# A change to a kernel

A Trainium2 kernel in raw Bass. Each change is traced through the code before it is run; then its result is given, and at the end why.

## The inputs

From the reference program:

~~~python
D_MODEL = 1024
BATCH = 1
SEQ = 512
DEPTH = 1
HEAD_DIM = 64
MIX_WIDTH = D_MODEL
ATTN_WIDTH = MIX_WIDTH // 2
ATTN_Q_HEADS = ATTN_WIDTH // HEAD_DIM
ATTN_KV_HEADS = 2
KV_WIDTH = ATTN_KV_HEADS * HEAD_DIM
WINDOW = 128
ATTN_BLOCK = 128
RWKV_WIDTH = MIX_WIDTH // 4
RWKV_HEADS = RWKV_WIDTH // HEAD_DIM
DECAY_LORA = 64
ICLR_LORA = 64
RWKV_LN_EPS = 64e-5
GLA_VAL_WIDTH = MIX_WIDTH // 4
GLA_HEADS = 4
GLA_VAL_DIM = GLA_VAL_WIDTH // GLA_HEADS
GLA_KEY_WIDTH = GLA_VAL_WIDTH // 2
GLA_KEY_DIM = GLA_KEY_WIDTH // GLA_HEADS
GLA_GATE_LORA = 16
GLA_GATE_NORMALIZER = 16.0
GLA_CHUNK = 64
IN_SPLITS = (ATTN_WIDTH, KV_WIDTH, KV_WIDTH, ATTN_WIDTH,
             3 * RWKV_WIDTH, RWKV_WIDTH,
             GLA_KEY_WIDTH, GLA_KEY_WIDTH, GLA_VAL_WIDTH, GLA_VAL_WIDTH)
IN_WIDTH = 2 * ATTN_WIDTH + 2 * KV_WIDTH + 4 * RWKV_WIDTH + 2 * GLA_KEY_WIDTH + 2 * GLA_VAL_WIDTH
NORM_EPS = 1e-6
DEPTH_2 = 2
N_META = 16
BLOCK_Q = 128
ROPE_THETA = 10000.0
RMS_EPS = 1e-6
def setup_inputs(seed=0):
    out = dict(first_inputs(seed))
    for name, value in second_inputs(seed + 1).items():
        if name != "x":
            out[name + "_2"] = value
    return out
def setup_inputs(seed=0):
    import zlib
    import numpy as np
    out = dict(_drawn_inputs(seed))
    spreads = {}
    factors = {'attn_sinks': 4.357,
     'rwkv_mu_w': 8.0,
     'rwkv_a0': 4.001,
     'rwkv_k_k': 5.165,
     'rwkv_k_a': 2.887,
     'rwkv_ln_w': 3.394,
     'rwkv_ln_b': 4.687,
     'gla_gk_b': 3.448,
     'gla_norm_w': 3.373,
     'da_lambda_q1_2': 8.0,
     'da_subln_2': 3.265,
     'dsa_norm_2': 4.327,
     'dsa_idx_k_norm_2': 5.623,
     'ffn_norm_2': 2.877,
     'ffn_conv_b_2': 2.923}
    for name, (base, spread) in spreads.items():
        noise = np.random.default_rng([zlib.crc32(name.encode()), seed]).standard_normal(out[name].shape)
        drawn = base * np.exp(spread * noise) if base else spread * noise
        out[name] = __import__('jax').numpy.asarray(drawn.astype(out[name].dtype))
    for name, factor in factors.items():
        out[name] = (out[name] * factor).astype(out[name].dtype)
    return out
~~~

## The kernel

This version passes the check below. Parts that the changes do not touch are left out, as marked.

~~~python
import math
from contextlib import ExitStack
import numpy as np
from concourse import mybir
P = 128
D = 1024
KT = D // P
T1 = 512
META = 16
T2 = T1 + META
HALF = T2 // 2
KEEP = META - 4
# ... lines 13 to 36 left out
N_OUT = 8
N_DA = 24
# ... lines 39 to 45 left out
S_DA = S_OUT1 + N_OUT
S_DAO = S_DA + N_DA
# ... lines 48 to 54 left out
def build(nc, ins, out_t):
# ... lines 56 to 78 left out
    psum = ctx.enter_context(nc.psum_tensor("banks", [P, 8, 512], F32))
    h = sb("h", [P, KT, T2])
    cols = sb("cols", [P, NCOL])
    ident = sb("ident", [P, P])
    ones = sb("ones", [P, P])
# ... lines 84 to 303 left out
    names = """once_dve once_pe once_act r_sums r_pointwise r_inputs r_norm_pe r_norm_dve r_norm_act slot_used params_in x_in consts_in meta_in out_stored dve_step act_step
        c_in c_silu x_in_2 cond_in ada_copied ada_cols lora_in gate_in gate_used norm_sq norm_sum norm_var norm_std hn_ready shift_diff lora_scaled
# ... lines 306 to 316 left out
    S = {n: sem(n) for n in names}
# ... lines 318 to 354 left out
    OUT_BANKS = (2, 6, 1, 5, 3, 7, 0, 4)
# ... lines 356 to 386 left out
    def idx_step(g, k):
        if g not in IDX_AT:
            return None
        first, end = IDX_AT[g]
        every = KT // (end - first)
        return first + k // every if k % every == 1 else None
    def idx_bank(u, c):
        n = IDX_UNITS[u][0]
        return psum[0:TILES[n][1], 6 + c, 0:keys(n) - META]
    def idx_relu(u, c):
        n = IDX_UNITS[u][0]
        return prob_more[0:TILES[n][1], u % 2 * 2 + c, 0:keys(n) - META]
    def turned(j):
        return psum[:, 6 + (j + 1) % 2, :]
    def turned_last():
        return psum[:, 5, 0:P].rearrange("p (j t) -> p j t", j=8)
    DA_UNITS = [(hd, n) for hd in range(8) for n in range(4)]
    DA_LAST = 16
    DA_UNITS.insert(DA_LAST, (None, 4))
    DA_ITEMS = [0, 1, 2, 3, None, 4, 5, 6, 7]
    DA_ENDS = {DA_UNITS.index((hd, 3) if hd is not None else (None, 4)): hd for hd in DA_ITEMS}
    DA_N = len(DA_UNITS)
    def item_bank(hd):
        return 6 + DA_ITEMS.index(hd) % 2
    def unit_cols(hd):
        first = DA_UNITS.index((hd, 0))
        return slice(first, first + 4)
    DSA_UNITS = [(p, n) for p in range(8) for n in range(4)]
    DSA_UNITS[16:16] = [(None, 0), (None, 1)]
    LAST_AT = [v for v, (p, n) in enumerate(DSA_UNITS) if p is None]
    def values_done(v):
        return DA_N + v + 1 + sum(x <= v for x in LAST_AT)
    def outputs_done(v):
        return len(DA_ITEMS) + v + 1 + sum(x <= v for x in LAST_AT)
    HIGH_UNITS = {(None, 1): (0, 4), **{(p, 3): (p, p + 1) for p in range(4, 7)}}
    def hn_base(v):
        return KT * (v + 1)
    POOL_SLOTS = (S_DA + 2, *range(S_DSA + 3, S_DSAO + 2))
    def split_of(n):
        if n in POOL_SLOTS:
            return S["w_split_p"], POOL_SLOTS.index(n) + 1
        return S["w_split_d"], n - S_SPLIT + 1 - sum(m < n for m in POOL_SLOTS)
    def split_at(n):
        if n == S_DA + 2:
            return w_third[:, 0, :], w_third[:, 1, :]
        if n == N_SLOTS - 1:
            return hn_hi_flat[:, 0:KT * P], hn_lo_flat[:, 0:KT * P]
        return w_hi[:, (n - S_DA) % SPLIT, :], w_lo[:, (n - S_DA) % SPLIT, :]
    END = (slice(META, META + T1 // 2), slice(META + T1 // 2, T2))
    def tokens(v):
        return slice((0, KEEP, META)[max(0, v - 4)], T2)
    def square_sum(v):
        return prob1(0) if v == 2 else u_c[:, 0, :]
    def square(v, k):
        if k == 0:
            return square_sum(v)
# ... lines 443 to 449 stand in the diff
            pe.wait_ge(*split_of(n))
            return [w.rearrange("p (k m) -> p k m", k=KT) for w in split_at(n)]
        ALL = ((0, HALF), (HALF, T2))
        KEPT = ((KEEP, KEEP + HALF_K), (KEEP + HALF_K, T2))
        OUTPUT = ((META, T2),)
        def both(g, w, x, j, k, first, last, parts=ALL):
            for a, (lo, hi) in enumerate(parts):
                o = psum[:, 2 * (g % 3) + a, 0:hi - lo]
                mm(o, w[0][:, j, :], x[0][:, k, lo:hi], start=first, stop=False)
                mm(o, w[0][:, j, :], x[1][:, k, lo:hi], start=False, stop=False)
                ins_ = mm(o, w[1][:, j, :], x[0][:, k, lo:hi], start=False, stop=last)
            return ins_
        def norm_sum(v, parts=ALL):
            pe.wait_ge(S["sq_used"], (KT - 1) * (v - 1))
            for a, (lo, hi) in enumerate(parts):
                last = mm(psum[:, 6 + a, 0:hi - lo], ones[:, :], square_sum(v)[:, lo:hi], start=True, stop=True)
            last.then_inc(S["norm_sum"], 1)
        def project(s0, groups, v, free, after=None, parts=ALL, between=None):
            for g in groups:
                w = slot(s0 + g)
                free(g)
                for k in range(KT):
                    if g == 0:
                        pe.wait_ge(S["hn_ready"], hn_base(v) + k + 1)
                    last = both(g, w, (hn_hi, hn_lo), k, k, k == 0, k == KT - 1, parts)
                    if k == KT - 1:
                        last.then_inc(S["slot_used"], 1)
                    if between:
                        between(g, k)
                if g == 0:
                    norm_sum(v, parts)
                if after:
                    after(g)
        def v_transpose(j, base):
            pe.wait_ge(S["v_ch"], base + j + 1)
            if j >= 1:
                pe.wait_ge(S["v_tok"], base + j)
            for n, w in TILES:
                dst = psum[:, 6, n * P:(n + 1) * P] if n < 4 else psum[0:16, 7, 0:P]
                last = nc.tensor.transpose(dst, vch[:, j % 2, n * P:n * P + w], ident[:, :])
            last.then_inc(S["v_tr"], 1)
        def dsa_attention():
            def scores(v):
                p, n = DSA_UNITS[v]
                if v >= 2:
                    pe.wait_ge(S["a_max"], DA_N + 2 * (v - 1))
                if p is None:
                    for a in range(2):
                        for g in range(4):
                            last = mm(psum[32 * g:32 * g + 32, 2 * (v % 2) + a, 0:HALF], qlast[:, 4 * n + g, :],
                                      kz[:, 4 * n + g, a * HALF:(a + 1) * HALF], start=True, stop=True)
                else:
                    for c in range(2):
                        r = slice(64 * c, 64 * c + 64)
                        last = mm(psum[:, 2 * (v % 2) + c, 0:keys(n)], qs[r, p, n * P:(n + 1) * P], kz[r, p, 0:keys(n)], start=True, stop=True)
                last.then_inc(S["a_sc"], 1)
            def transposes(v):
                p, n = DSA_UNITS[v]
                pe.wait_ge(S["a_prob"], DA_N + v + 1)
                pe.wait_ge(S["a_pt"], DA_N + v)
                if p is None:
                    for j, (_, kj) in enumerate(TILES):
                        last = nc.tensor.transpose(psum[0:kj, 4 + j // 4, j % 4 * P:(j % 4 + 1) * P], dsa_prob(v, 0)[:, j * P:j * P + kj], ident[:, :])
                else:
                    for c in range(2):
                        for j in range(n + 1):
                            last = nc.tensor.transpose(psum[:, 4 + c, j * P:(j + 1) * P], dsa_prob(v, c)[:, j * P:(j + 1) * P], ident[:, :])
                last.then_inc(S["a_tr"], 1)
            def values(v):
                p, n = DSA_UNITS[v]
                if v == 0:
                    pe.wait_ge(S["v_tok"], 16)
                pe.wait_ge(S["a_pt"], DA_N + v + 1)
                if v >= 2:
                    pe.wait_ge(S["a_o"], outputs_done(v - 2))
                if p is None:
                    for j, (_, kj) in enumerate(TILES):
                        for g in range(4):
                            e = (4 * n + g) * P
                            last = mm(psum[32 * g:32 * g + 32, 6 + v % 2, 0:P], pt2[0:kj, v % 2, j // 4, j % 4 * P + 32 * g:j % 4 * P + 32 * g + 32],
                                      vtok[0:kj, j, e:e + P], start=j == 0, stop=j == 4)
                else:
                    for j in range(n + 1):
                        for c in range(2):
                            e = p * P + 64 * c
                            last = mm(psum[64 * c:64 * c + 64, 6 + v % 2, 0:P], vtok[:, j, e:e + 64], pt2[:, v % 2, c, j * P:(j + 1) * P],
                                      start=j == 0, stop=j == n)
                last.then_inc(S["a_pv"], 1)
            def turn_last(v):
# ... lines 539 to 546 stand in the diff
                if v - 3 in LAST_AT:
                    turn_last(v - 3)
                if v >= 2:
                    values(v - 2)
                if v < N:
                    transposes(v)
        def da_attention():
            def scores(v):
                hd, n = DA_UNITS[v]
                if v in (DA_LAST, DA_LAST + 1):
                    pe.wait_ge(S["a_exp"], 2 * v)
                elif v >= 2:
                    pe.wait_ge(S["a_exp"], 2 * (v - 1))
                if hd is None:
                    for a in range(2):
                        for par in range(2):
                            for g in range(4):
                                for c in range(2):
                                    r = slice(64 * c, 64 * c + 64)
                                    mm(psum[32 * g:32 * g + 32, 2 * c + a, 0:HALF], da_qlast[r, 2 * g + par, :],
                                       kz[r, 2 * g + par, a * HALF:(a + 1) * HALF], start=par == 0, stop=par == 1 and a == 0)
                    for c in range(2):
                        last = mm(psum[:, 2 * c + 1, 4 * P - HALF:HALF], eye16b[0:16, :], causalb[0:16, 0:16], start=False, stop=True)
                else:
                    for c in range(2):
                        r = slice(64 * c, 64 * c + 64)
                        mm(psum[:, 2 * (v % 2) + c, 0:keys(n)], qs[r, hd, n * P:(n + 1) * P], kz[r, hd, 0:keys(n)], start=True, stop=False)
                    for c in range(2):
                        last = mm(psum[:, 2 * (v % 2) + c, n * P:(n + 1) * P], identb[:, :], causalb[:, :], start=False, stop=True)
                last.then_inc(S["a_sc"], 1)
            def transposes(v):
                hd, n = DA_UNITS[v]
                pe.wait_ge(S["a_prob"], v + 1)
                if v in (DA_LAST, DA_LAST + 1):
                    pe.wait_ge(S["a_pt"], v)
                elif v >= 2:
                    pe.wait_ge(S["a_pt"], v - 1)
                for j in range(n + 1):
                    kj = TILES[j][1]
                    o = psum[:, 4 + v % 2, j * P:(j + 1) * P] if j < 4 else psum[0:16, 5, 0:P]
                    last = nc.tensor.transpose(o, prob(v, 0)[:, j * P:j * P + kj], ident[:, :])
                last.then_inc(S["a_tr"], 1)
            def values(v):
                hd, n = DA_UNITS[v]
                pe.wait_ge(S["a_pt"], v + 1)
                item = DA_ITEMS.index(hd)
                if n in (0, 4) and item >= 2:
                    pe.wait_ge(S["a_o"], item - 1)
                if hd is None:
                    for j, (_, kj) in enumerate(TILES):
                        for g in range(4):
                            r = slice(32 * g, 32 * g + 32)
                            w = pt[:, v % 2, j * P + 32 * g:j * P + 32 * g + 32] if j < 4 else pt_last[0:16, r]
                            last = mm(psum[r, item_bank(hd), 0:2 * P], w, vtok[0:kj, j, 2 * g * P:2 * (g + 1) * P], start=j == 0, stop=j == 4)
                else:
                    for j in range(n + 1):
                        last = mm(psum[:, item_bank(hd), n * P:(n + 1) * P], pt[:, v % 2, j * P:(j + 1) * P], vtok[:, j, hd * P:(hd + 1) * P],
                                  start=j == 0, stop=j == n)
                last.then_inc(S["a_pv"], 1)
            for v in range(3):
                scores(v)
            for v in range(DA_N + 1):
                if v + 3 < DA_N:
                    scores(v + 3)
# ... lines 611 to 614 left out
        def output_transposes(j):
# ... lines 616 to 620 left out
            for n in range(4):
                last = nc.tensor.transpose(turned(j)[:, n * P:(n + 1) * P], otok[:, n, j * P:(j + 1) * P], ident[:, :])
            last.then_inc(S["hd_tr"], 1)
        def da_output():
            pe.wait_ge(S["hd_done"], 1)
            pe.wait_ge(S["a_pt"], DA_N)
            nc.tensor.transpose(psum[:, 5, 0:P], otok[:, 4, 0:P], ident[:, :]).then_inc(S["o_last_tr"], 1)
# ... lines 628 to 637 left out
                        last.then_inc(S["slot_used"], 1)
                if k + 2 < KT:
                    output_transposes(k + 2)
        def residual(s0, base, first_free, parts=ALL, first=0):
            for g in range(first, KT):
                w = slot(s0 + g)
                if g >= 3:
                    pe.wait_ge(S["res_done"], base + g - 2)
                else:
                    first_free(g)
                for k in range(KT):
                    if g == 0:
                        pe.wait_ge(S["o_split"], base // 2 + k + 1)
                    last = both(g, w, (o_hi, o_lo), k, k, k == 0, k == KT - 1, parts)
                last.then_inc(S["slot_used"], 1)
        def residual_read(g, base):
            pe.wait_ge(S["res_done"], base + (7, 8, 6)[g])
        def ffn(i, v, s_up, s_down, base, up_parts=ALL, down_parts=ALL):
            def free(g):
                if g < 3:
                    residual_read(g, base - 8)
                else:
                    pe.wait_ge(S["u_evac"], N_UP * i + g - 2)
            project(s_up, range(N_UP), v, free, parts=up_parts)
            n = s_down
            for g in range(KT - i):
                if g >= 3:
                    pe.wait_ge(S["res_done"], base + g - 2)
                else:
                    pe.wait_ge(S["u_evac"], N_UP * (i + 1))
                for part in range(3):
                    w = slot(n)
                    for k in range(8 * part, min(8 * part + 8, FT)):
                        if g == 0:
                            pe.wait_ge(S["a_ready"], FT * i + k + 1)
                        last = both(g, w, (a_hi, a_lo), k % 8, k, k == 0, k == FT - 1, down_parts)
                    last.then_inc(S["slot_used"], 1)
                    n += 1
        pe.wait_ge(S["once_dve"], 1)
        mm(psum[:, 0, 0:2], ones[:, :], stat2[:, 0:2], start=True, stop=True).then_inc(S["once_pe"], 1)
        pe.wait_ge(S["once_act"], 1)
        def da_free(g):
            g -= 3
            if g < 0:
                return
            if g < 16:
                pe.wait_ge(S["rope_read"], g // 2 + 1)
            else:
                pe.wait_ge(S["v_ch"], g - 16 + 1)
        def da_after(g):
            if g > 16:
                v_transpose(g - 17, 0)
        first_two = [slot(S_DA), slot(S_DA + 1)]
        for k in range(KT):
            pe.wait_ge(S["hn_ready"], hn_base(2) + k + 1)
            for g in range(2):
                last = both(g, first_two[g], (hn_hi, hn_lo), k, k, k == 0, k == KT - 1)
# ... lines 695 to 702 stand in the diff
        pe.wait_ge(S["once_dve"], 2)
        da_attention()
        da_output()
        def da_o_free(g):
            pe.wait_ge(S["a_pt"], DA_N)
        residual(S_DAO, 0, da_o_free, first=2)
        ffn(0, 3, S_UP0, S_DOWN0, 8)
        def dsa_free(g):
            if g < 3:
                residual_read(g, 8)
                return
            g -= 3
            if g < G_WI:
                pe.wait_ge(S["once_dve"], 3)
            elif g == G_WI:
                pe.wait_ge(S["once_dve"], 5)
            elif g < G_Q:
                pe.wait_ge(S["rope_read"], 8 + (g - G_QI) // 2 + 1)
            elif g < G_V:
                pe.wait_ge(S["rope_read"], 10 + (g - G_Q) // 2 + 1)
            else:
                pe.wait_ge(S["v_ch"], 8 + g - G_V + 1)
        def index_key_sums():
            pe.wait_ge(S["once_act"], 2)
            pe.wait_ge(S["norm_var"], 5)
            for a in range(2):
                last = mm(psum[:, 6 + a, 0:HALF], ones[:, :], prob1(0)[:, a * HALF:(a + 1) * HALF], start=True, stop=True)
            last.then_inc(S["once_pe"], 1)
        def index_weights_turned():
            pe.wait_ge(S["once_dve"], 5)
            for n, w in TILES[1:]:
                last = nc.tensor.transpose(psum[0:w, 6, (n - 1) * P:n * P], wch[:, n * P:n * P + w], ident[:, :])
            last.then_inc(S["once_pe"], 1)
        def index_scores(g, k):
            u = idx_step(g, k)
            if u is None:
                return
            if u:
                pe.wait_ge(S["i_relu"], 2 * u)
            else:
                for b in range(2):
                    pe.wait_ge(scattered[b], 128 * 5)
                pe.wait_ge(S["once_dve"], 7)
            n, p = IDX_UNITS[u]
            for c in range(2):
                r = slice(64 * c, 64 * c + 64)
                last = mm(idx_bank(u, c), qi_sb[r, p, n * P:n * P + TILES[n][1]], ki2[r, META:keys(n)], start=True, stop=True)
            last.then_inc(S["i_sc"], 1)
        def dsa_after(g):
            if g == 1:
                index_key_sums()
            if g == 3:
                index_weights_turned()
# ... lines 756 to 761 stand in the diff
        pe.wait_ge(S["q_last"], 1)
        dsa_attention()
        def dsa_o_free(g):
            pe.wait_ge(S["a_max"], DA_N + 2 * len(DSA_UNITS))
            pe.wait_ge(S["a_pt"], DA_N + len(DSA_UNITS))
        residual(S_DSAO, 16, dsa_o_free, KEPT)
        ffn(1, 5, S_UP1, S_DOWN1, 24, KEPT, OUTPUT)
        def last_sum(a):
            pe.wait_ge(S["sq_used"], (KT - 1) * 5 + a)
            mm(psum[:, 6 + a, 0:T1 // 2], ones[:, :], square_sum(6)[:, END[a]], start=True, stop=True).then_inc(S["norm_sum"], 1)
        pe.wait_ge(S["res_done"], 24 + KT - 3)
        w = []
        for a in range(2):
            o = psum[:, 2 * ((KT - 1) % 3) + a, 0:T1 // 2]
            for k in range(FT):
                if a == 0 and k % 8 == 0:
                    w.append(slot(N_SLOTS - 3 + k // 8))
                mm(o, w[k // 8][0][:, k % 8, :], a_hi[:, k, END[a]], start=k == 0, stop=False)
                mm(o, w[k // 8][0][:, k % 8, :], a_lo[:, k, END[a]], start=False, stop=False)
                last = mm(o, w[k // 8][1][:, k % 8, :], a_hi[:, k, END[a]], start=False, stop=k == FT - 1)
                if a == 1 and k == 3:
                    last_sum(0)
            last.then_inc(S["slot_used"], 1)
        last_sum(1)
    def pool_block2(pool):
        g = nc.gpsimd
        def weight_rest(n):
            pool.wait_ge(S["w_hi_done"], n - S_SPLIT + 1)
            hi, lo = split_at(n)
            g.tensor_tensor(lo, raw[:, (n - S_DA) % RAW, :], hi.bitcast(F32), ALU.subtract).then_inc(S["w_split_p"], 1)
        def output_rests(base):
            for k in range(KT):
                pool.wait_ge(S["o_hi"], base + k + 1)
                g.tensor_tensor(o_lo[:, k, :], oT[:, k, :], o_hi[:, k, :].bitcast(F32), ALU.subtract).then_inc(S["o_split"], 1)
        weight_rest(POOL_SLOTS[0])
        pool.wait_ge(S["norm_var"], 3)
        g.memset(da_qlast, 0.0).then_inc(S["zeroed"], 1)
        pool.wait_ge(S["norm_var"], 5)
        g.memset(qlast, 0.0).then_inc(S["zeroed"], 1)
        for n in POOL_SLOTS[1:]:
            weight_rest(n)
        output_rests(8)
    def weight_high(act, n):
        if n >= N_SLOTS:
            return
        if n < S_DA:
            act.wait_ge(S["slot_used"], n - SPLIT + 1 if n >= S_SPLIT + SPLIT else S_IN1)
            act.wait_ge(*ring_loaded(n))
            nc.scalar.activation(ring_hi(n), ring_slot(n), ACT.Copy).then_inc(S["w_hi_done"], 1)
            return
        act.wait_ge(S["slot_used"], S_DA if n == S_DA + 2 else S_DOWN1 if n == N_SLOTS - 1 else max(S_DA, n - SPLIT + 1))
        j = n - S_DA
        act.wait_ge(raw_loaded[j % RAW], 16 * (j // RAW + 1))
        nc.scalar.activation(split_at(n)[0], raw[:, j % RAW, :], ACT.Copy).then_inc(S["w_hi_done"], 1)
    def act_block2(act):
        A = nc.scalar.activation
# ... lines 818 to 821 left out
        A(stat2[:, 6:7], ones[:, 0:1], ACT.Sqrt)
# ... lines 823 to 833 left out
        def norm_root(v):
            act.wait_ge(S["norm_var"], v + 1)
# ... lines 836 to 967 left out
        for i in range(8):
            if i:
                ahead(S_DA + 2 * i)
            if i:
                scatter(i - 1, (i - 1) % 4, to_plain_q if i <= 4 else to_k)
            ahead(S_DA + 2 * i + 1)
# ... lines 974 to 976 left out
        for g in range(16, N_DA):
            ahead(S_DA + g)
# ... lines 979 to 1008 left out
        A(stat2[:, 6:7], ones[:, 0:1], ACT.Sqrt)
# ... lines 1010 to 1014 left out
        for a in range(2):
            act.wait_ge(S["res_done"], 24 + KT + a)
            A(square(6, KT - 1)[:, END[a]], h[:, KT - 1, END[a]], ACT.Square).then_inc(S["norm_sq"], 1)
            if a == 0:
                act.wait_ge(S["norm_var"], 7)
                A(rs[:, END[0]], rs[:, END[0]], ACT.Sqrt).then_inc(S["norm_std"], 1)
        act.wait_ge(S["norm_var"], 8)
# ... lines 1022 to 1025 left out
    def vector_block2(ve, st):
        V = nc.vector
        def weight_low(n):
# ... lines 1029 to 1032 left out
            V.tensor_tensor(lo, raw[:, (n - S_DA) % RAW, :], hi.bitcast(F32), ALU.subtract).then_inc(S["w_split_d"], 1)
# ... lines 1034 to 1044 left out
        def norm_scale(v, between=None):
            ve.wait_ge(S["norm_sum"], v + 1)
            r = rs[:, tokens(v)]
            if v < 5:
                V.tensor_scalar(halves(r), psum[:, 6:8, 0:HALF], 1.0 / D, EPS, ALU.mult, ALU.add).then_inc(S["norm_var"], 1)
            elif v == 5:
                V.tensor_scalar(halves(r), psum[:, 6:8, 0:HALF_K], 1.0 / D, EPS, ALU.mult, ALU.add).then_inc(S["norm_var"], 1)
            else:
                V.tensor_scalar(r, psum[:, 6, 0:T1], 1.0 / D, EPS, ALU.mult, ALU.add).then_inc(S["norm_var"], 1)
# ... lines 1054 to 1294 left out
        weight_low(S_DA)
        ve.wait_ge(S["norm_sum"], 2)
        V.tensor_scalar(rs[:, 0:T1], bank(1), 1.0 / D, 1e-6, ALU.mult, ALU.add).then_inc(S["norm_var"], 1)
        weight_low(S_DA + 1)
# ... lines 1299 to 1313 left out
        norm_scale(2, S_DA + 3)
# ... lines 1315 to 1317 left out
        for i in range(8):
            if i == 4:
                tables_times(-8.0)
            rope(i, S_DA, 2 * i)
        values(S_DA, 16, 0, True)
# ... lines 1323 to 1418 left out
        def last_variance(a):
            ve.wait_ge(S["norm_sum"], 7 + a)
            V.tensor_scalar(rs[:, END[a]], psum[:, 6 + a, 0:T1 // 2], 1.0 / D, EPS, ALU.mult, ALU.add).then_inc(S["norm_var"], 1)
# ... lines 1422 to 1444 left out
    def _(sp):
# ... lines 1446 to 1467 left out
        sp.dma_start(ident[:, :], ins["ident"]).then_inc(S["tables_in"], 16)
# ... lines 1469 to 1475 left out
            sp.dma_start(dst, ins[name]).then_inc(S["consts_in"], 16)
        for n in range(S_IN1 + 10, S_DA):
            refill(n)
            j = n - S_IN1 - 20
            if 0 <= j < N_GATE:
                if j:
                    sp.wait_ge(S["gate_used"], j)
                sp.dma_start(gate_w, ins["gate_w"][j]).then_inc(S["gate_in"], 16)
        SCATTER_AFTER = {S_DSA + 10 + 2 * (i - 8): i for i in range(8, 18)}
        def dsa_scatter(i):
            sp.wait_ge(S["rope_done"], i + 1)
            for r in range(4):
                m = 4 * ((i - 8) % 2 if i < 10 else (i - 10) % 4) + r
                dst = (qi_sb if i < 10 else qs if i < 14 else kz)[:, m // 2, :]
                for half, src in enumerate((rope_t(i, 0), rope_t(i, 3))):
                    at = 64 * (m % 2) + 32 * half
                    sp.dma_start(dst[at:at + 32], src[32 * r:32 * r + 32, :]).then_inc(scattered[i % 2], 16)
        sp.wait_ge(S["hn_ready"], 3 * KT)
        for r in range(RAW):
            sp.dma_start(raw[:, r, :], ins["weights"][S_DA + r]).then_inc(raw_loaded[r], 16)
        for j in range(RAW, N_SLOTS - S_DA):
            sp.wait_ge(*split_of(S_DA + j - RAW))
            sp.dma_start(raw[:, j % RAW, :], ins["weights"][S_DA + j]).then_inc(raw_loaded[j % RAW], 16)
            if S_DA + j in SCATTER_AFTER:
                dsa_scatter(SCATTER_AFTER[S_DA + j])
        def store(a, k, end):
            sp.wait_ge(S["final_done"], (KT + 1) * a + 1 + end)
            sp.dma_start(out_t[:, k:end, END[a].start - META:END[a].stop - META], h[:, k:end, END[a]]).then_inc(S["out_stored"], 16)
        for a in range(2):
            for k in range(0, KT, 4 - 2 * a):
                store(a, k, k + 4 - 2 * a)
        sp.wait_ge(S["out_stored"], 16 * 6)
    @block.tensor
    def _(pe):
        mm = nc.tensor.matmul
        def slot(n):
            pe.wait_ge(*ring_loaded(n))
            return ring_slot(n).rearrange("p (k m) -> p k m", k=KT)
        def split_slot(n):
            pe.wait_ge(*split_of(n))
            return [w(n).rearrange("p (k m) -> p k m", k=KT) for w in (ring_hi, ring_lo)]
        def three(out, w, k, x_hi, x_lo, start, stop):
            mm(out, w[0][:, k, :], x_hi, start=start, stop=False)
            mm(out, w[0][:, k, :], x_lo, start=False, stop=False)
            return mm(out, w[1][:, k, :], x_hi, start=False, stop=stop)
        def norm_sums1():
            for k in range(KT):
                pe.wait_ge(S["norm_sq"], k + 1)
                last = mm(bank(1), ones[:, :], hn1[:, k, 0:T1], start=k == 0, stop=k == KT - 1)
            last.then_inc(S["norm_sum"], 1)
        pe.wait_ge(S["zero_cols"], 1)
        norm_sums1()
        def ada_columns(q):
            pe.wait_ge(S["ada_copied"], q + 1)
            for j in range(4):
                last = mm(psum[:, (6, 7, 3, 2)[q], j:j + 1], ada_row[:, q, j * P:(j + 1) * P], ones[:, 0:1], start=True, stop=True)
# ... lines 1532 to 1537 stand in the diff
                r = slice(32 * (k % 4), 32 * (k % 4) + 32)
                at = 4 * (q % 2)
                last = mm(psum[r, 2 + q, :], c_pad[:, k, :], ring[:, at:at + 4, k * P:(k + 1) * P], start=k < 4, stop=k >= 4)
            last.then_inc(S["slot_used"], 4)
            if q:
                ada_columns(q - 1)
        ada_columns(3)
        def free_bank(n):
            if n == ALONE or n == ALONE + 1:
                pe.wait_ge(S["in1_evac"], n - 4)
            elif n > ALONE:
                pe.wait_ge(S["in1_evac"], n - 1)
            elif n >= 8:
                pe.wait_ge(S["in1_evac"], n - 7)
        def in1(item, g, between=None):
            w = split_slot(S_IN1 + g)
            free_bank(item)
            for k in range(KT):
                if g == 1:
                    pe.wait_ge(S["hn_ready"], KT + k + 1)
                last = three(in_bank(item), w, k, h1_hi(k), h1_lo(k), k == 0, k == KT - 1)
                if k == KT - 1:
                    last.then_inc(S["slot_used"], 1)
                if between:
                    between(k)
        w = slot(S_IN1)
        for k in range(KT):
            pe.wait_ge(S["hn_ready"], k + 1)
            last = mm(bank(0), w[:, k, :], h1[:, k, 1:T1 + 1], start=k == 0, stop=False)
        last.then_inc(S["slot_used"], 1)
        pe.wait_ge(S["shift_diff"], KT)
        pe.wait_ge(S["lora_scaled"], KT)
        for k in range(KT):
            last = mm(bank(0), loraW[:, k, :], zb_d(k), start=False, stop=k == KT - 1)
        last.then_inc(S["lora_done"], 1)
        for g in range(1, 8):
            in1(g, g)
        pe.wait_ge(S["in1_evac"], 2)
        pe.wait_ge(S["c_in"], 32)
        for j in range(5):
            free_bank(8 + j)
            mm(bank((8 + j) % 8), lora2[:, j, :], (low if j < 4 else glow), start=True, stop=True).then_inc(S["lora_done"], 1)
        for g in range(8, 12):
            in1(g + 5, g)
        def v1_transposes():
            pe.wait_ge(S["in1_evac"], ALONE - 1)
            pe.wait_ge(S["tables_in"], 32)
            for t in range(4):
                last = nc.tensor.transpose(psum[:, 7, t * P:(t + 1) * P], v1[:, t * P:(t + 1) * P], ident[:, :])
            last.then_inc(S["v1_trans"], 1)
        v1_transposes()
        units = [(n, g) for n in range(4) for g in range(4)]
        def s1_scores(u):
            n, g = units[u]
            lo = max(0, n - 1) * P
            w = (n + 1) * P - lo
            if u >= 2:
# ... lines 1595 to 1601 left out
        def s1_transposes(u):
# ... lines 1603 to 1607 left out
            for s in range(2):
                for b in range(blocks):
                    j = s * blocks + b
                    last = nc.tensor.transpose(psum[:, 6, j * P:(j + 1) * P], p1[:, u % 2, s, b * P:(b + 1) * P], ident[:, :])
# ... lines 1612 to 1644 left out
        def spread_columns(out, src):
            for n in range(4):
                for s in range(2):
                    last = mm(out[64 * s:64 * s + 64, n * P:(n + 1) * P], src[:, 2 * n + s:2 * n + s + 1].to_broadcast([P, 64]), ident[:, :],
                              start=True, stop=True)
            return last
        def g_scores(lv):
# ... lines 1652 to 1656 left out
            if lv in (3, 4):
                keep_streaming(4 * (lv % 2), 3)
# ... lines 1659 to 1691 left out
        for j in range(2):
            for c in range(4):
                last = nc.tensor.transpose(psum[:, 4 + j, c * P:(c + 1) * P], gv[:, j, c * P:(c + 1) * P], ident[:, :])
            last.then_inc(S["g_tr"], 1)
        keep_streaming(7, 7)
        g_scores(0)
        pe.wait_ge(S["g_qk"], 1)
        for c in range(3):
            last = nc.tensor.transpose(psum[:, 6, c * P:(c + 1) * P], g_kd[:, c * P:(c + 1) * P], ident[:, :])
# ... lines 1701 to 1705 left out
        keep_streaming(6, 12)
# ... lines 1707 to 1808 left out
            last.then_inc(S["r_wps"], 1)
        for i in range(2):
            pe.wait_ge(S["r_wsb"], i + 1)
            for c in range(8):
                m = 8 * i + c
                last = both_heads(lambda s: r_out(i, 3, c, s), r_x[:, m, 1, :], r_t1[:, m, :])
            last.then_inc(S["r_ups"], 1)
            pe.wait_ge(S["r_wtsb"], i + 1)
            for c in range(8):
                m = 8 * i + c
                last = both_heads(lambda s: r_out(i, 0, c, s), r_wtt[:, m, :], r_tok[:, m, 1, :])
            last.then_inc(S["r_mps"], 1)
        for i in range(2):
            pe.wait_ge(S["r_usb"], i + 1)
            for c in range(7):
                m = 8 * i + c
                both_heads(lambda s: r_out(i, 2, c, s), r_tok[:, m, 1, :], r_ub[:, m, :], stop=False)
                last = both_heads(lambda s: r_out(i, 2, c, s), r_tok[:, m, 2, :], r_tok[:, m, 3, :], start=False)
            last.then_inc(S["r_kps"], 1)
        for i in range(2):
            pe.wait_ge(S["r_wsb"], 3 + i)
            pe.wait_ge(S["r_msb"], i + 1)
        for c in range(1, 7):
            for i in range(2):
                m = 8 * i + c
                pe.wait_ge(S["r_ssb"], i + 1 if c == 1 else r_last(i, c - 1))
                both_heads(lambda s: r_out(i, 1 if c % 2 else 3, 0, s), r_mt[:, m, :], r_s[:, m, :]).then_inc(S["r_sps"], 1)
        for i in range(2):
            pe.wait_ge(S["r_ssb"], r_last(i, 6))
            for c in range(8):
                m = 8 * i + c
                last = both_heads(lambda s: r_out(i, 0, c, s), r_wt[:, m, :], r_s[:, m, :])
            last.then_inc(S["r_dps"], 1)
        for i in range(2):
            pe.wait_ge(S["r_dsb"], i + 1)
            for c in range(8):
                m = 8 * i + c
                both_heads(lambda s: r_out(i, 2, c, s), r_s[:, m, :], r_zr[:, m, 1, :], stop=False)
                both_heads(lambda s: r_out(i, 2, c, s), r_u[:, m, :], r_pr[:, m, 1, :], start=False, stop=False)
                last = both_heads(lambda s: r_out(i, 2, c, s), r_tok[:, m, 3, :], r_pr[:, m, 3, :], start=False)
            last.then_inc(S["r_yps"], 1)
        for i in range(2):
            pe.wait_ge(S["r_ysb"], i + 1)
            mm(r_bank(i, 1), bones, sg[:, i, :], start=True, stop=True).then_inc(S["r_norm_pe"], 1)
        for i in range(2):
            pe.wait_ge(S["r_norm_act"], i + 1)
            column_sums(r_bank(i, 3), r_bon[:, i, :]).then_inc(S["r_norm_pe"], 1)
        for i in range(2):
            pe.wait_ge(S["r_norm_dve"], i + 5)
            spread_columns(r_bank(i, 0), r_cols[:, 16 + 8 * i:24 + 8 * i]).then_inc(S["r_norm_pe"], 1)
        for g in range(N_OUT):
            w = split_slot(S_OUT1 + g)
            for j, k in enumerate(MIX_ORDER):
                if g == 0:
                    pe.wait_ge(S["hn_ready"], 2 * KT + j + 1)
                last = three(bank(OUT_BANKS[g]), w, k, mix_hi(k), mix_lo(k), j == 0, j == KT - 1)
# ... lines 1865 to 1870 stand in the diff
        g = nc.gpsimd
        g.memset(zb[:, :, 0:1], 0.0).then_inc(S["zeroed"], 1)
        def g_distance(lv):
            n = T1 // (2 << lv)
            e, b = g_e(lv), g_b.rearrange("p (n w) -> p n w", w=2 << lv)
            edge = b[:, :, (1 << lv) - 1:1 << lv].to_broadcast([P, n, 1 << lv])
            g.tensor_tensor(g_half(e, lv, 1), b[:, :, 1 << lv:2 << lv], edge, ALU.subtract)
            g.tensor_tensor(g_half(e, lv, 0), edge, b[:, :, 0:1 << lv], ALU.subtract).then_inc(S["g_diff"], 1)
        pool.wait_ge(S["g_cum"], 1)
        pool.wait_ge(S["lora_done"], 6)
        for lv in range(3):
            g_distance(lv)
        pool.wait_ge(S["slot_used"], S_IN1 + N_IN1)
        g.memset(g_at, 0.0).then_inc(S["g_zero"], 1)
        pool.wait_ge(S["s1_out"], 16)
        pool.wait_ge(S["s1_pv"], 16)
        for lv in range(3, 7):
            if lv >= 5:
                pool.wait_ge(S["g_lvl"], lv - 4)
            g_distance(lv)
        for lv in range(1, 6):
            for i in range(2):
                if lv == 1:
                    pool.wait_ge(S["r_masked"], 4 * i + 4)
                else:
                    pool.wait_ge(S["r_tps"], 2 * (lv - 2) + i + 1)
                    if lv == 2:
                        pool.wait_ge(S["x_upd"], i + 1)
                g.tensor_tensor(items(r_n[:, lv % 2], i), items(r_pr, i)[:, :, 0, :], lvlmask[:, lv:lv + 1, :].to_broadcast([P, 8, 64]),
                                ALU.mult).then_inc(S["r_nready"], 1)
        pool_block2(pool)
    @block.scalar
    def _(act):
        A = nc.scalar.activation
        st = Steps(act, S["act_step"])
        act.wait_ge(S["c_in"], 16)
        act.wait_ge(S["zero_cols"], 2)
        A(c_pad[:, :, 0:1], c_col.rearrange("p (k o) -> p k o", o=1), ACT.Silu).then_inc(S["c_silu"], 1)
        for k in range(KT):
            if k % 4 == 0:
                act.wait_ge(S["x_in_2" if k else "x_in"], 16)
            A(hn1[:, k, 0:T1], h[:, k, META:T2], ACT.Square).then_inc(S["norm_sq"], 1)
        act.wait_ge(S["norm_var"], 1)
        A(rs[:, 0:T1], rs[:, 0:T1], ACT.Sqrt).then_inc(S["norm_std"], 1)
        for q in range(4):
            act.wait_ge(S["slot_used"], 4 * q + 4)
            A(ada_row[:, q, :], psum[:, 2 + q, :], ACT.Copy).then_inc(S["ada_copied"], 1)
        for k in range(KT):
            act.wait_ge(S["hn_ready"], k + 1)
            A(h1_hi(k), h1[:, k, 1:T1 + 1], ACT.Copy).then_inc(S["x_hi"], 1)
        weight_high(act, S_SPLIT)
        weight_high(act, S_SPLIT + 1)
        def take(item):
            if item < 8 and item != 0:
                act.wait_ge(S["slot_used"], S_IN1 + item + 1)
            elif item == 0:
# ... lines 1927 to 2095 left out
        for g in range(N_OUT):
# ... lines 2097 to 2099 left out
            if g < N_OUT - 1:
                A(y1(g), bank(OUT_BANKS[g]), ACT.Copy)
            A(hn1[:, g, 0:T1], bank(OUT_BANKS[g]), ACT.Square).then_inc(S["norm_sq"], 1)
        A(y1(N_OUT - 1), bank(OUT_BANKS[N_OUT - 1]), ACT.Copy)
        for n in range(S_DA, S_DA + SPLIT + 1):
            weight_high(act, n)
        act.wait_ge(S["norm_var"], 2)
# ... lines 2107 to 2109 left out
    def _(ve):
        V = nc.vector
        st = Steps(ve, S["dve_step"])
        V.memset(ones[:, :], 1.0).then_inc(S["zero_cols"], 1)
        V.memset(c_pad, 0.0).then_inc(S["zero_cols"], 1)
        ve.wait_ge(S["norm_sum"], 1)
        V.tensor_scalar(rs[:, 0:T1], bank(1), 1.0 / D, 1e-6, ALU.mult, ALU.add).then_inc(S["norm_var"], 1)
# ... lines 2117 to 2408 left out
        V.tensor_copy(identb[:, :], ident[:, :])
        V.tensor_scalar(causalb[:, :], causalf[:, :], -1.0, None, ALU.mult)
        V.tensor_copy(eye16b[0:16, :].rearrange("p (a m) -> p a m", a=8), ident[0:16, 0:16].rearrange("p (a m) -> p a m", a=1).to_broadcast([16, 8, 16]))
# ... lines 2412 to 2506 left out
def _constants():
# ... lines 2508 to 2533 left out
    return {
        "ident": eye, "bones": same64.astype(f32),
# ... lines 2536 to 2552 left out
~~~

## The check

Each version is built for the chip and then run in the instruction-level simulator with its race detector on. The run must end, and the outputs must be finite and agree with the reference within bounds. A version can fail by a data race, a semaphore race, a deadlock, NaN or inf, wrong values, a read of memory that it has not written, or a refusal by the build. The simulator fills memory that was never written with NaN and refuses most reads of bytes that still belong to an earlier tile.

## Change 1, to the kernel above

~~~diff
--- before.py
+++ after.py
@@ -443,7 +443,7 @@
         return prob1(1 + k % 2) if v == 2 else sq[:, k % 2, :]
     def keep_streaming(b, count):
         for _ in range(count):
-            nc.tensor.matmul(psum[:, b, 0:P], ones[:, :], ident[:, :], start=True, stop=True)
+            nc.tensor.matmul(psum[:, b, 0:P], ones[:, :], ones[:, :], start=True, stop=True)
     def tensor_block2(pe):
         mm = nc.tensor.matmul
         def slot(n):
@@ -539,8 +539,10 @@
                 pe.wait_ge(S["a_o"], outputs_done(v) - 1)
                 nc.tensor.transpose(psum[:, 6 + v % 2, P:2 * P], last_rows_sb[:, v % 2, :], ident[:, :]).then_inc(S["a_pv"], 1)
             N = len(DSA_UNITS)
-            for v in range(3):
-                scores(v)
+            scores(0)
+            scores(1)
+            keep_streaming(4, 18)
+            scores(2)
             for v in range(N + 2):
                 if v + 3 < N:
                     scores(v + 3)
@@ -695,8 +697,13 @@
                 if k == KT - 1:
                     last.then_inc(S["slot_used"], 1)
         norm_sum(2)
-        project(S_DA, range(2, N_DA), 2, da_free, da_after)
+        project(S_DA, range(2, 3), 2, da_free, da_after)
+        pe.wait_ge(S["norm_var"], 3)
+        keep_streaming(6, 14)
+        project(S_DA, range(3, N_DA), 2, da_free, da_after)
+        keep_streaming(0, 11)
         v_transpose(7, 0)
+        keep_streaming(0, 5)
         for b in range(2):
             pe.wait_ge(scattered[b], 128 * 4)
         pe.wait_ge(S["v_tok"], 8)
@@ -756,6 +763,7 @@
             if g > 23:
                 v_transpose(g - 24, 8)
         project(S_DSA, range(N_DSA), 4, dsa_free, dsa_after, between=index_scores)
+        keep_streaming(4, 5)
         v_transpose(7, 8)
         for b in range(2):
             pe.wait_ge(scattered[b], 128 * 9)
@@ -1532,6 +1540,8 @@
             last.then_inc(S["ada_cols"], 1)
         pe.wait_ge(S["c_silu"], 1)
         for q in range(4):
+            if q == 2:
+                keep_streaming(0, 14)
             for m in range(4 * q, 4 * q + 4):
                 pe.wait_ge(w_loaded[m % RING], 16 * (m // RING + 1))
             for k in range(KT):
@@ -1865,6 +1875,7 @@
             last.then_inc(S["slot_used"], 1)
         pe.wait_ge(S["y_sum"], KT - 1)
         mm(bank(1), ones[:, :], hn1[:, 0, 0:T1], start=True, stop=True).then_inc(S["norm_sum"], 1)
+        keep_streaming(OUT_BANKS[0], 36)
         tensor_block2(pe)
     @block.gpsimd
     def _(pool):
~~~

### Trace

1. The diff, hunk by hunk:
- `keep_streaming`: the moving operand becomes `ones` instead of `ident`. All callers are affected.
- `dsa_attention`: `scores(0)`, `scores(1)`, then 18 matmuls into bank 4, columns 0:128, then `scores(2)`.
- After `norm_sum(2)`: `project` is split at group 3. Between the halves come `pe.wait_ge(S["norm_var"], 3)` and 14 matmuls into bank 6. After the second half come 11 matmuls into bank 0, `v_transpose(7, 0)`, and 5 more into bank 0.
- After the `S_DSA` project: 5 matmuls into bank 4.
- Conditioning loop: at `q == 2`, 14 matmuls into bank 0.
- After the sum into `bank(1)`: 36 matmuls into `OUT_BANKS[0]`, which is bank 2.

2. The operand. `ones` and `ident` are both made by `sb(name, [P, P])`, so shape and default dtype agree. `ones` already serves as a moving operand in `ada_row[...], ones[:, 0:1]`. The output is 128 fp32 columns in one bank, from TensorE, which is legal. The new values are 128.0, finite. Could the earliest call read `ones` before it is written? `V.memset(ones[:, :], 1.0).then_inc(S["zero_cols"], 1)` is the first increment, and PE has `pe.wait_ge(S["zero_cols"], 1)` before `norm_sums1()`. The new early call comes later on the same queue. `ident` arrives by a DMA counted on `tables_in`, which PE first waits for in `v1_transposes`; the swap removes that operand from the early call.

3. Old callers, banks 4 or 0 in `g_scores`, 7, and 6: they write the same places with 128 in place of 1. Does anything consume the value? Matmuls with `start=True` overwrite, and the lines that follow in `g_scores` are left out. No printed line accumulates onto these columns, and a consumer would already have been getting a stray 1.

4. Conditioning loop. At q=0 the accumulators are in bank 2, q=1 bank 3, q=2 bank 4, q=3 bank 5. `ada_columns` uses banks 6, 7, 3, 2 in turn. Norm sums use `bank(1)`. Bank 0 is first meant for the `S_IN1` group, `mm(bank(0), w[:, k, :], ..., start=k == 0`, later on PE. Each q closes its accumulation before the next, so the 14 `start=True` matmuls clear bits only in bank 0, where no group is open. The later group starts with its own `start`. The Trainium skill's PSUM page says a clearing matmul affects only its own bank and quadrants. No reader of bank 0 precedes.

5. Bank 2 after the output projection. Its reader is ScalarE: for g=0, `A(y1(g), bank(OUT_BANKS[g]), ACT.Copy)` followed by the Square that increments `norm_sq`. Can PE write bank 2 while that Copy or Square runs? PE first passes `pe.wait_ge(S["y_sum"], KT - 1)`, seven additions covering eight squares that end in `hn1[:, 0, 0:T1]`. The adding lines are left out, but the sum fed to the matmul needs group 0's square. The Copy for g=0 precedes that Square on ScalarE, which the TensorE page describes as strict FIFO. The printed `mm(bank(1), ...)` overwrites group 2's bank under exactly this wait, and group 0 is two groups older. After the 36 matmuls, the next PE writers are bank 0 and then `both(g=1)` into banks 2 and 3 with `first` set, in PE order.

6. The wait on `norm_var`. Increments in DVE order: the first variance gives 1, the one after `weight_low(S_DA)` gives 2, `norm_scale(2, ...)` gives 3. All are on DVE, so no two queues can meet the wait in different orders. Could it hang? `norm_scale(2)` needs `norm_sum` at 3. PE increments that at `norm_sums1`, at `bank(1)`, and in `norm_sum(2)`, which comes before the new wait. The `norm_var` increment is the first instruction after DVE's wait, ahead of the `between` work and of every `rope`. Before it DVE has `weight_low(S_DA)`, `weight_low(S_DA + 1)` and left-out lines feeding `hn_ready`, which PE has already consumed for groups 0 and 1.

7. Group 2 itself, between `norm_sum(2)` and the wait: `slot(S_DA + 2)` waits for the Pool split, whose `weight_high` asks for `slot_used` at `S_DA`, already reached. `da_free(2)` returns, and `da_after(2)` does nothing. No circular need on `norm_var` appears: Pool runs `weight_rest(POOL_SLOTS[0])` before its own wait for 3. Group 3 keeps its `rope_read` wait, and `slot_used` counts are unchanged because the ranges 2 and 3..23 still cover 2..23.

8. Bank 6 there. `norm_sum(2)` wrote banks 6 and 7; `norm_scale(2)` reads `psum[:, 6:8, 0:HALF]` and its completion is the third increment. PE writes bank 6 only after it. The next user is `v_transpose(0, 0)`, later on PE, so the bank has no reader in between.

9. Bank 0 after the DA project. Groups go to banks 2*(g%3) and +1: g=21 to 0 and 1, g=22 to 2 and 3, g=23 to 4 and 5. The suspicion is that group 21 is still being evacuated. `da_after(23)` runs `v_transpose(6, 0)`, which waits `v_ch` at 7; group 16+j gives `v_ch` j+1, so groups 16..22 have been read. `da_free` uses the same count to reuse both banks. Group 21 needs only 6. The second burst, of 5, comes after `v_ch` 8. DA `scores(0)` then overwrites bank 0 with `start=True`.

10. Bank 4 after the `S_DSA` project. `G_V` and `N_DSA` are not printed, but `g > 23: v_transpose(g - 24, 8)` with a separate `v_transpose(7, 8)` makes the last g equal to 30 and, as in DA, the first value group 23. Group 30 goes to banks 0 and 1, 29 to 4 and 5, 28 to 2 and 3. Group 30 alone may be unread: `v_transpose(6, 8)` waited `v_ch` at 15, which covers groups 23..29. Bank 4 held group 29, so it is free, by exactly one group.

11. Bank 4 within `dsa_attention`. Scores 0 and 1 use banks 0..3. `v_transpose(7, 8)` waited `v_ch` 16. Nothing has written bank 4 since except the bursts; `transposes(0)` writes it afterwards on PE, and the reader waits for `a_tr`. `scores(2)` retains its `a_max` wait, and score order 0, 1, 2 is unchanged.

12. Weighing. No new semaphore increments exist, the one new wait has a producer that does not depend on later PE work, and each burst lands in a bank whose last reader is waited for. The riskiest access is the burst into bank 4 right after the `S_DSA` project; `pe.wait_ge(S["v_ch"], base + j + 1)` with base 8 and j=6 closes it. The residue of risk lies in left-out evacuation lines. The forecast is a pass.

Verdict before the run: it passes the check (chance of passing: 90 in 100).

### Result

The version passed the check. It also gave the right result on a Trainium2 chip.

## Why change 1 passed

A near version read memory that it had not written, or went out of bounds:

~~~text
RuntimeError: Attempt to read data for sbuf tensor ident (id: 8) accessed memory that's uninitialized
~~~

From that version to this one:

~~~diff
--- before.py
+++ after.py
@@ -444,5 +444,5 @@
     def keep_streaming(b, count):
         for _ in range(count):
-            nc.tensor.matmul(psum[:, b, 0:P], ones[:, :], ident[:, :], start=True, stop=True)
+            nc.tensor.matmul(psum[:, b, 0:P], ones[:, :], ones[:, :], start=True, stop=True)
     def tensor_block2(pe):
         mm = nc.tensor.matmul
~~~

The easiest place to break is the early burst, `if q == 2: keep_streaming(0, 14)`. It runs in the conditioning loop, long before PE's first printed wait on the tables, `pe.wait_ge(S["tables_in"], 32)` in `v1_transposes`. `ident` is filled by `sp.dma_start(ident[:, :], ins["ident"]).then_inc(S["tables_in"], 16)`, and no printed wait orders that DMA before the burst.

The line that keeps it right is the changed helper, with `ones[:, :], ones[:, :]` as both operands. `V.memset(ones[:, :], 1.0).then_inc(S["zero_cols"], 1)` is the first `zero_cols` increment, and PE passes `pe.wait_ge(S["zero_cols"], 1)` before `norm_sums1()`, ahead of the burst on the same queue.

The near version differs only in the moving operand, `ident[:, :]`, and its message says that a read of `ident` met uninitialized memory. The message names no instruction; the reader is likely this burst, since the other printed calls stand after `v1_transposes`. There the passing kernel's `ident` operand was protected by the `tables_in` wait.

The rule, that a tile must be written before it is read, comes from the check and the message. The destination holds too: no group is open in bank 0, which the `S_IN1` group later opens with `start=k == 0`.

The trace in hindsight. The forecast was right. Step 2 decided it: `ones` is written under `zero_cols`, while `ident` waits on `tables_in`, so "the swap removes that operand from the early call". Step 12 nevertheless ranked the bank 4 burst as riskiest, and the near run points to the operand of the early burst instead. Recounted: `v_ch` 7 and 15 cover value groups up to 22 and 29. Steps 3, 5 and 10 rested partly on left-out lines: the lines that follow in `g_scores`, the additions behind `y_sum`, and the values of `G_V` and `N_DSA`. The passes in the simulator and on a chip found no fault in these places.

To carry over. When a helper that issues filler matmuls gains an earlier call site, check for each operand which write fills it and which wait on that engine precedes the earliest call, as well as whether the destination bank is free.
